# A change to a kernel

A Trainium2 kernel in Tile. Each change is traced through the code before it is run; then its result is given, and at the end why.

## The inputs

From the reference program:

~~~python
D_MODEL = 2048
BATCH = 1
SEQ = 512
DEPTH = 1
CHUNK = 64
N_MIXERS = 4
N_CONV_LAYERS = len(range(0, DEPTH, N_MIXERS))
N_POOL_LAYERS = len(range(1, DEPTH, N_MIXERS))
N_ATT_LAYERS = len(range(2, DEPTH, N_MIXERS))
N_SSM_LAYERS = len(range(3, DEPTH, N_MIXERS))
D_FF = 4 * D_MODEL
CONV_WIDTH = 3
POOL_WINDOWS = (2, 4, 8, 16)
N_POOL_GROUPS = len(POOL_WINDOWS)
POOL_GROUP = D_MODEL // N_POOL_GROUPS
ATT_HEAD_DIM = 128
ATT_HEADS = D_MODEL // ATT_HEAD_DIM
ATT_LEFT_CHUNKS = 8
ATT_PAD = ATT_LEFT_CHUNKS * CHUNK
ATT_BAND = ATT_PAD + CHUNK
REL_CLIP = 256
MASK_VALUE = -1e30
SSM_GROUP = 16
SSM_GROUPS = D_MODEL // SSM_GROUP
SSM_STATE = 64
SSM_BLOCK = 16
SSM_N_BLOCKS = SSM_GROUPS // SSM_BLOCK
DT_MIN = 1e-3
DT_MAX = 1e-1
RMS_EPS = 1e-6
kernel_name = 'interleaved_hybrid_streaming_encoder'
_drawn_inputs = setup_inputs
def setup_inputs(seed: int = 0) -> dict:
    key = jax.random.key(seed)
    ks = jax.random.split(key, 32)
    f32 = jnp.float32
    def nrm(k, shape, scale):
        return jax.random.normal(k, shape, f32) * scale
    nA, nB, nC, nD = N_CONV_LAYERS, N_POOL_LAYERS, N_ATT_LAYERS, N_SSM_LAYERS
    G, N = SSM_GROUPS, SSM_STATE
    inv_d = D_MODEL ** -0.5
    return {
        'x': nrm(ks[0], (BATCH, SEQ, D_MODEL), 1.0),
        'norm_mix': 1.0 + nrm(ks[1], (DEPTH, D_MODEL), 0.02),
        'norm_mlp': 1.0 + nrm(ks[2], (DEPTH, D_MODEL), 0.02),
        'mlp_w1': nrm(ks[3], (DEPTH, D_MODEL, D_FF), inv_d),
        'mlp_w2': nrm(ks[4], (DEPTH, D_FF, D_MODEL), D_FF ** -0.5),
        'conv_w_in': nrm(ks[5], (nA, D_MODEL, 3 * D_MODEL), inv_d),
        'conv_w': nrm(ks[6], (nA, CONV_WIDTH, D_MODEL), CONV_WIDTH ** -0.5),
        'conv_w_out': nrm(ks[7], (nA, D_MODEL, D_MODEL), inv_d),
        'pool_w_in': nrm(ks[8], (nB, D_MODEL, D_MODEL), inv_d),
        'pool_w_group': nrm(ks[9], (nB, N_POOL_GROUPS, POOL_GROUP, POOL_GROUP), POOL_GROUP ** -0.5),
        'pool_scale': 1.0 + nrm(ks[10], (nB, D_MODEL), 0.1),
        'att_w_qkv': nrm(ks[11], (nC, D_MODEL, 3 * D_MODEL), inv_d),
        'att_q_norm': 1.0 + nrm(ks[12], (nC, ATT_HEAD_DIM), 0.02),
        'att_k_norm': 1.0 + nrm(ks[13], (nC, ATT_HEAD_DIM), 0.02),
        'att_rel_bias': nrm(ks[14], (nC, ATT_HEADS, 2 * REL_CLIP + 1), 0.5),
        'att_w_out': nrm(ks[15], (nC, D_MODEL, D_MODEL), inv_d),
        'ssm_a_re': -0.5 + nrm(ks[16], (nD, G, N), 0.01),
        'ssm_a_im': math.pi * jnp.arange(N, dtype=f32) + nrm(ks[17], (nD, G, N), 0.01),
        'ssm_log_dt': jax.random.uniform(ks[18], (nD, G), f32, math.log(DT_MIN), math.log(DT_MAX)),
        'ssm_b_re': nrm(ks[19], (nD, G, N, SSM_GROUP), (2 * SSM_GROUP) ** -0.5),
        'ssm_b_im': nrm(ks[20], (nD, G, N, SSM_GROUP), (2 * SSM_GROUP) ** -0.5),
        'ssm_c_re': nrm(ks[21], (nD, G, SSM_GROUP, N), (2 * N) ** -0.5 * 4.0),
        'ssm_c_im': nrm(ks[22], (nD, G, SSM_GROUP, N), (2 * N) ** -0.5 * 4.0),
        'ssm_d': nrm(ks[23], (nD, D_MODEL), 1.0),
        'ssm_w_glu': nrm(ks[24], (nD, D_MODEL, 2 * D_MODEL), inv_d),
    }
def setup_inputs(seed=0):
    import zlib
    import numpy as np
    out = dict(_drawn_inputs(seed))
    spreads = {}
    factors = {'norm_mlp': 3.657}
    for name, (base, spread) in spreads.items():
        noise = np.random.default_rng([zlib.crc32(name.encode()), seed]).standard_normal(out[name].shape)
        drawn = base * np.exp(spread * noise) if base else spread * noise
        out[name] = __import__('jax').numpy.asarray(drawn.astype(out[name].dtype))
    for name, factor in factors.items():
        out[name] = (out[name] * factor).astype(out[name].dtype)
    return out
~~~

## The kernel

This version passes the check below.

~~~python
from contextlib import ExitStack
import concourse.bass as bass
import concourse.tile as tile
from concourse import mybir
from concourse.masks import make_identity
from concourse._compat import with_exitstack
F32 = mybir.dt.float32
F32R = mybir.dt.float32r
AF = mybir.ActivationFunctionType
ALU = mybir.AluOpType
P = 128
D = 2048
S = 512
DFF = 8192
KT = D // P
NP = KT // 2
HS = S // 2
GC = 256
XC = 512
NG = D // GC
NCH = DFF // D
QK = 4
WARM = 22
RING = 3
RMS_EPS = 1e-6
Y11, T1, T2, Y22, T3, Y21, T4 = range(7)
X11, S1, S2, S4, S3, X12, X22 = range(7)
@with_exitstack
def trunk_kernel(
    ctx: ExitStack,
    tc: tile.TileContext,
    x: bass.AP,
    norm_mix: bass.AP,
    norm_mlp: bass.AP,
    mlp_w1: bass.AP,
    mlp_w2: bass.AP,
    conv_w_in: bass.AP,
    conv_w: bass.AP,
    conv_w_out: bass.AP,
    out: bass.AP,
):
    nc = tc.nc
    x, out = x[0], out[0]
    w_in, w_out = conv_w_in[0], conv_w_out[0]
    w1, w2 = mlp_w1[0], mlp_w2[0]
    act, dve, pe = nc.scalar, nc.vector, nc.tensor
    dram = ctx.enter_context(tc.tile_pool(name="dram", bufs=1, space=bass.MemoryType.DRAM))
    cst = ctx.enter_context(tc.tile_pool(name="cst", bufs=1))
    wp = ctx.enter_context(tc.tile_pool(name="wp", bufs=2))
    psum = ctx.enter_context(tc.tile_pool(name="psum", bufs=8, space=bass.MemoryType.PSUM))
    x_res = dram.tile([NG, P, 2 * S], F32, name="x_res")
    x_mid = [dram.tile([NG, P, 2 * S], F32, name=f"x_mid{i}") for i in range(NCH)]
    t_mid = dram.tile([NP, P, 4, HS], F32, name="t_mid")
    hidden = [dram.tile([NP, P, 8, HS], F32, name=f"hidden{i}") for i in range(NCH)]
    cst.tile([P, 224], F32, name="lead")
    ident = cst.tile([P, P], F32, name="ident")
    ones = cst.tile([P, P], F32, name="ones")
    rows = cst.tile([5 * KT, P], F32, name="rows")
    par = cst.tile([P, P], F32, name="par")
    rbc = cst.tile([P, S], F32, name="rbc")
    ssq = cst.tile([P, S], F32, name="ssq")
    def gain(which, kt):
        return par[:, which * KT + kt : which * KT + kt + 1]
    def tap(i, kt):
        return par[:, (2 + i) * KT + kt : (2 + i) * KT + kt + 1]
    def split(hi, lo, src):
        act.copy(hi, src)
        dve.tensor_tensor(out=lo, in0=src, in1=hi.bitcast(F32), op=ALU.subtract)
    def bank():
        return psum.tile([P, S], F32, tag="acc", name="acc")
    def squares(xk, first, pool):
        if first:
            act.activation(ssq, xk, AF.Square)
        else:
            sq = pool.tile([P, S], F32, tag="sq", name="sq")
            act.activation(sq, xk, AF.Square)
            dve.tensor_tensor(out=ssq, in0=ssq, in1=sq, op=ALU.add)
    def token_factors(pool):
        total = bank()
        pe.matmul(total, ones, ssq, start=True, stop=True)
        m = pool.tile([P, S], F32, tag="sq", name="m")
        t = pool.tile([P, S], F32, tag="sq", name="t")
        dve.tensor_scalar(m, total, 1.0 / D, RMS_EPS, op0=ALU.mult, op1=ALU.add)
        act.activation(t, m, AF.Sqrt)
        dve.reciprocal(rbc, t)
        dve.tensor_tensor(out=t, in0=rbc, in1=rbc, op=ALU.mult)
        dve.tensor_tensor(out=t, in0=t, in1=m, op=ALU.mult)
        dve.tensor_scalar(t, t, -0.5, 1.5, op0=ALU.mult, op1=ALU.add)
        dve.tensor_tensor(out=rbc, in0=rbc, in1=t, op=ALU.mult)
    def load(w, r0, c0):
        r = wp.tile([P, KT, GC], F32, tag="r", name="r")
        for k in range(0, KT, QK):
            src = w[r0 + k * P : r0 + (k + QK) * P, c0 : c0 + GC]
            nc.sync.dma_start(r[:, k : k + QK, :], src.rearrange("(k p) c -> p k c", p=P))
        return r
    def operand(src, shape):
        hi = wp.tile(shape, F32R, tag="whi", name="whi", bufs=RING)
        lo = wp.tile(shape, F32R, tag="wlo", name="wlo", bufs=RING)
        split(hi, lo, src)
        return hi, lo
    def unit(acc, r, k0, a_hi, a_lo, k_first=False):
        hi, lo = operand(r[:, k0 : k0 + QK, :], [P, QK, GC])
        js, ks = range(2), range(QK)
        for j, k in [(j, k) for k in ks for j in js] if k_first else [(j, k) for j in js for k in ks]:
            cs = slice(j * P, (j + 1) * P)
            a, b = a_hi[:, k0 + k, :], a_lo[:, k0 + k, :]
            first, last = k0 + k == 0, k0 + k == KT - 1
            pe.matmul(acc[j], hi[:, k, cs], a, start=first, stop=False)
            pe.matmul(acc[j], hi[:, k, cs], b, start=False, stop=False)
            pe.matmul(acc[j], lo[:, k, cs], a, start=False, stop=last)
    def plain(w, c0, a_hi, a_lo):
        acc = [bank() for _ in range(2)]
        r = load(w, 0, c0)
        for k0 in range(0, KT, QK):
            unit(acc, r, k0, a_hi, a_lo)
        return acc
    def quarters(r):
        v = r.rearrange("p (k h) c -> p k h c", h=2)
        x11, x12, x21, x22 = v[:, :, 0, :P], v[:, :, 1, :P], v[:, :, 0, P:], v[:, :, 1, P:]
        shape = [P, NP, P]
        s_a = wp.tile(shape, F32, tag="s", name="s")
        s_b = wp.tile(shape, F32, tag="s", name="s")
        def tt(o, a, b, op=ALU.subtract):
            dve.tensor_tensor(out=o, in0=a, in1=b, op=op)
        tt(s_a, x21, x22, ALU.add)
        yield X11, operand(x11, shape)
        tt(s_b, s_a, x11)
        yield S1, operand(s_a, shape)
        yield S2, operand(s_b, shape)
        tt(s_a, x12, s_b)
        yield S4, operand(s_a, shape)
        tt(x21, x11, x21)
        yield S3, operand(x21, shape)
        yield X12, operand(x12, shape)
        yield X22, operand(x22, shape)
    def fast(r, forms, c):
        bx, by, bz = (bank()[:, :HS] for _ in range(3))
        sums = {X11: bx, S1: bz, S2: bx, S4: bz, S3: bx, X12: by, X22: bx}
        t0, t1 = slice(0, HS), slice(HS, S)
        for i, (hi, lo) in quarters(r):
            acc = sums[i]
            f_hi, f_lo = forms[i]
            for k in range(NP):
                first, last = k == 0 and i in (X11, S1, X12), k == NP - 1
                pe.matmul(acc, hi[:, k, :], f_hi[:, k, :], start=first, stop=False, skip_group_check=True)
                pe.matmul(acc, hi[:, k, :], f_lo[:, k, :], start=False, stop=False, skip_group_check=True)
                pe.matmul(acc, lo[:, k, :], f_hi[:, k, :], start=False, stop=last, skip_group_check=True)
            if i == X11:
                act.copy(c[:, 0, t0], acc)
            elif i == S1:
                act.copy(c[:, 1, t1], acc)
            elif i == S2:
                act.copy(c[:, 0, t1], acc)
            elif i == X22:
                act.copy(c[:, 1, t0], acc)
            else:
                o = {S4: c[:, 0, t1], S3: c[:, 1, t1], X12: c[:, 0, t0]}[i]
                dve.tensor_tensor(out=o, in0=acc, in1=o, op=ALU.add)
    def differences(q):
        for o, a, b in ((4, 1, 0), (5, 3, 4), (6, 3, 1), (7, 2, 5)):
            dve.tensor_tensor(out=q[:, o, :], in0=q[:, a, :], in1=q[:, b, :], op=ALU.subtract)
    PLACE = {Y11: 0, Y21: 2, Y22: 3, T1: 4, T2: 5, T3: 6, T4: 7}
    es_h = ExitStack()
    hp = es_h.enter_context(tc.tile_pool(name="hp", bufs=1))
    h_hi = hp.tile([P, KT, S], F32R, name="h_hi")
    h_lo = hp.tile([P, KT, S], F32R, name="h_lo")
    cw = es_h.enter_context(tc.tile_pool(name="cw", bufs=2))
    dve.memset(ones, 1.0)
    dve.memset(rows, 0.0)
    make_identity(nc, ident)
    act.dma_start(rows[:KT], norm_mix[0].rearrange("(k p) -> k p", p=P))
    act.dma_start(rows[KT : 2 * KT], norm_mlp[0].rearrange("(k p) -> k p", p=P))
    act.dma_start(rows[2 * KT :], conv_w[0].rearrange("t (k p) -> (t k) p", p=P))
    warm = bank()
    for _ in range(WARM):
        pe.matmul(warm[:, :P], ones, ones, start=True, stop=True)
    pc = bank()
    pe.transpose(pc[:, : 5 * KT], rows, ident[: 5 * KT, : 5 * KT])
    dve.tensor_copy(par[:, : 5 * KT], pc[:, : 5 * KT])
    parts = [D, 2 * D, 0]
    acc_n = [[bank() for _ in range(2)] for _ in range(2)]
    r_n = [wp.tile([P, KT, GC], F32, tag="r", name="r") for _ in range(2)]
    XK = XC // P
    with tc.tile_pool(name="xin", bufs=2, side="right", reuse_waits="tile") as xin:
        for c in range(D // XC):
            xn = xin.tile([P, S // P, XC], F32, tag="xn", name="xn")
            for b in range(S // P):
                nc.sync.dma_start(
                    xn[:, b, :], x[b * P : (b + 1) * P, c * XC : (c + 1) * XC]
                )
            for i in range(2):
                src = w_in[c * XC : (c + 1) * XC, parts[i] : parts[i] + GC]
                nc.sync.dma_start(
                    r_n[i][:, c * XK : (c + 1) * XK, :], src.rearrange("(k p) c -> p k c", p=P)
                )
            for j in range(0, XK, 2):
                xs = xin.tile([P, 2, S], F32, tag="xs", name="xs")
                for i in range(2):
                    kt = c * XK + j + i
                    pt = bank()
                    for b in range(S // P):
                        pe.transpose(
                            pt[:, b * P : (b + 1) * P], xn[:, b, (j + i) * P : (j + i + 1) * P], ident
                        )
                    act.activation(h_hi[:, kt, :], pt, AF.Copy, scale=gain(0, kt))
                    dve.scalar_tensor_tensor(
                        out=h_lo[:, kt, :], in0=pt, scalar=gain(0, kt),
                        in1=h_hi[:, kt, :].bitcast(F32), op0=ALU.mult, op1=ALU.subtract,
                    )
                    dve.tensor_copy(xs[:, i, :], pt)
                    squares(xs[:, i, :], kt == 0, cw)
                nc.sync.dma_start(x_res[(c * XK + j) // 2], xs.rearrange("p i t -> p (i t)"))
            for i in range(2):
                unit(acc_n[i], r_n[i], c * XK, h_hi, h_lo, k_first=c == 0)
        token_factors(cw)
    with tc.tile_pool(name="gp", bufs=1, side="right", reuse_waits="tile") as gp:
        g_hi = gp.tile([P, KT, S], F32R, name="g_hi")
        g_lo = gp.tile([P, KT, S], F32R, name="g_lo")
        pad = 16
        for n in range(NG):
            def part(i):
                if n == 0 and i < 2:
                    return acc_n[i]
                return plain(w_in, parts[i] + n * GC, h_hi, h_lo)
            acc_c = part(0)
            us = []
            for j in range(2):
                u = cw.tile([P, pad + S], F32, tag="u", name="u")
                dve.memset(u[:, pad - 2 : pad], 0.0)
                dve.tensor_tensor(out=u[:, pad:], in0=acc_c[j], in1=rbc, op=ALU.mult)
                us.append(u)
            acc_v = part(1)
            cvs = []
            for j in range(2):
                kt, u = n * 2 + j, us[j]
                cv = cw.tile([P, S], F32, tag="cv", name="cv")
                dve.tensor_tensor(out=cv, in0=acc_v[j], in1=rbc, op=ALU.mult)
                dve.tensor_tensor(out=u[:, pad:], in0=u[:, pad:], in1=cv, op=ALU.mult)
                act.activation(cv, u[:, pad - 2 : pad - 2 + S], AF.Copy, scale=tap(0, kt))
                for i in (1, 2):
                    dve.scalar_tensor_tensor(
                        out=cv, in0=u[:, pad - 2 + i : pad - 2 + i + S], scalar=tap(i, kt), in1=cv,
                        op0=ALU.mult, op1=ALU.add,
                    )
                dve.tensor_tensor(out=cv, in0=cv, in1=rbc, op=ALU.mult)
                cvs.append(cv)
            acc_b = part(2)
            for j in range(2):
                kt, cv = n * 2 + j, cvs[j]
                dve.tensor_tensor(out=cv, in0=acc_b[j], in1=cv, op=ALU.mult)
                split(g_hi[:, kt, :], g_lo[:, kt, :], cv)
        es_h.close()
        fa = ctx.enter_context(tc.tile_pool(name="fa", bufs=1, reuse_waits="tile"))
        def form(pool, i):
            return tuple(
                pool.tile([P, NP, HS], F32R, tag=f"f{n}{i}", name=f"f{n}") for n in ("hi", "lo")
            )
        forms = {i: form(fa, i) for i in (Y11, Y21, Y22)}
        with tc.tile_pool(name="ow", bufs=2, reuse_waits="tile") as ow:
            for n in range(NG):
                xt = ow.tile([P, 2, S], F32, tag="xt", name="xt")
                nc.sync.dma_start(xt.rearrange("p i t -> p (i t)"), x_res[n])
                acc = plain(w_out, n * GC, g_hi, g_lo)
                q = ow.tile([P, 8, HS], F32, tag="q", name="q")
                for j in range(2):
                    xk = xt[:, j, :]
                    dve.tensor_tensor(out=xk, in0=acc[j], in1=xk, op=ALU.add)
                    act.activation(
                        q[:, 2 * j : 2 * j + 2, :].rearrange("p h t -> p (h t)"), xk, AF.Copy,
                        scale=gain(1, 2 * n + j),
                    )
                nc.sync.dma_start(x_mid[0][n], xt.rearrange("p i t -> p (i t)"))
                for i in (Y11, Y21, Y22):
                    hi, lo = forms[i]
                    split(hi[:, n, :], lo[:, n, :], q[:, PLACE[i], :])
                differences(q)
                nc.sync.dma_start(t_mid[n], q[:, 4:, :])
                for j in range(2):
                    squares(xt[:, j, :], n + j == 0, ow)
    fb = ctx.enter_context(tc.tile_pool(name="fb", bufs=1, side="right", reuse_waits="tile"))
    home = {i: fa if i in (Y11, Y21, Y22) else fb for i in range(7)}
    def read(i, src, pool):
        f = pool.tile([P, NP, HS], F32, tag="q", name="f")
        nc.sync.dma_start(f, src.rearrange("k p t -> p k t"))
        made = form(home[i], i)
        split(*made, f)
        return made
    with tc.tile_pool(name="mw", bufs=2, reuse_waits="tile") as mw:
        for i, k in ((T1, 0), (T2, 1), (T3, 2), (T4, 3)):
            forms[i] = read(i, t_mid[:, :, k, :], mw)
        token_factors(mw)
        for n in range(DFF // GC):
            c = mw.tile([P, 2, S], F32, tag="c", name="c")
            fast(load(w1, 0, n * GC), forms, c)
            r = rbc.unsqueeze(1).to_broadcast([P, 2, S])
            dve.scalar_tensor_tensor(out=c, in0=c, scalar=0.0, in1=r, op0=ALU.max, op1=ALU.mult)
            q = mw.tile([P, 8, HS], F32, tag="q", name="q")
            act.activation(
                q[:, :4, :].rearrange("p q t -> p (q t)"), c.rearrange("p i t -> p (i t)"), AF.Square
            )
            differences(q)
            nc.sync.dma_start(hidden[n // NP][n % NP], q)
    with tc.tile_pool(name="vw", bufs=2, reuse_waits="tile") as vw:
        def finish(n, c):
            o = vw.tile([P, S // P, GC], F32, tag="o", name="o", bufs=1)
            for b in range(0, S // P, 2):
                pt = bank()
                for i in range(2):
                    for j in range(2):
                        pe.transpose(
                            pt[:, i * GC + j * P : i * GC + (j + 1) * P],
                            c[:, j, (b + i) * P : (b + i + 1) * P], ident,
                        )
                act.copy(o[:, b : b + 2, :].rearrange("p b c -> p (b c)"), pt)
            act.dma_start(out[:, n * GC : (n + 1) * GC].rearrange("(b p) c -> p b c", p=P), o)
        done = None
        for ch in range(NCH):
            for i in range(7):
                forms[i] = read(i, hidden[ch][:, :, PLACE[i], :], vw)
            for n in range(NG):
                xt = vw.tile([P, 2, S], F32, tag="xt", name="xt")
                nc.sync.dma_start(xt.rearrange("p i t -> p (i t)"), x_mid[ch][n])
                c = vw.tile([P, 2, S], F32, tag="c", name="c")
                fast(load(w2, ch * D, n * GC), forms, c)
                dve.tensor_tensor(out=c, in0=c, in1=xt, op=ALU.add)
                if ch < NCH - 1:
                    nc.sync.dma_start(x_mid[ch + 1][n], c.rearrange("p i t -> p (i t)"))
                else:
                    if done:
                        finish(*done)
                    done = n, c
        finish(*done)
_INS = [
    "x", "norm_mix", "norm_mlp", "mlp_w1", "mlp_w2", "conv_w_in", "conv_w", "conv_w_out",
]
_OUTS = [((1, S, D), "float32")]
def kernel(**inputs):
    import numpy as _np
    import concourse.bacc as _bacc
    import concourse.tile as _tile
    from concourse import mybir as _mybir
    from concourse.bass_utils import run_bass_kernel_spmd as _run
    nc = _bacc.Bacc("TRN2", target_bir_lowering=False, num_devices=1, dynamic_dma_scratch_size=1024)
    arrays, args = {}, []
    for name in _INS:
        a = _np.ascontiguousarray(inputs[name])
        arrays[f"in_{name}_dram"] = a
        args.append(nc.dram_tensor(f"in_{name}_dram", a.shape, _mybir.dt.from_np(a.dtype), kind="ExternalInput").ap())
    for i, (shape, dtype) in enumerate(_OUTS):
        dt = _mybir.dt.from_np(_np.dtype(dtype))
        args.append(nc.dram_tensor(f"out_{i}_dram", shape, dt, kind="ExternalOutput").ap())
    with _tile.TileContext(nc) as tc:
        trunk_kernel(tc, *args)
    r = _run(nc, [arrays], core_ids=[0])
    got = tuple(r.results[0][f"out_{i}_dram"] for i in range(len(_OUTS)))
    return got[0]
~~~

## The check

Each version is built for the chip and then run in the instruction-level simulator with its race detector on. The run must end, and the outputs must be finite and agree with the reference within bounds. A version can fail by a data race, a semaphore race, a deadlock, NaN or inf, wrong values, a read of memory that it has not written, or a refusal by the build. The simulator fills memory that was never written with NaN and refuses most reads of bytes that still belong to an earlier tile. Tile gives a tile its slot at its first write; tiles of one tag take their slots in the order in which the code first writes them, while other ready work may be reordered; a deadlock over slots is found when the kernel is built.

## Change 1, to the kernel above

~~~diff
--- before.py
+++ after.py
@@ -22,8 +22,11 @@
 QK = 4
 WARM = 22
 RING = 3
+LEAD = 2
 RMS_EPS = 1e-6
-Y11, T1, T2, Y22, T3, Y21, T4 = range(7)
+Y11, T1, T2, Y22, T3, Y21, T4, Y12 = range(8)
+PLACE = {Y11: 0, Y12: 1, Y21: 2, Y22: 3, T1: 4, T2: 5, T3: 6, T4: 7}
+HOME = {Y11: 0, Y12: 1, T1: 1, Y21: 2, Y22: 3}
 X11, S1, S2, S4, S3, X12, X22 = range(7)
 @with_exitstack
 def trunk_kernel(
@@ -50,15 +53,23 @@
     psum = ctx.enter_context(tc.tile_pool(name="psum", bufs=8, space=bass.MemoryType.PSUM))
     x_res = dram.tile([NG, P, 2 * S], F32, name="x_res")
     x_mid = [dram.tile([NG, P, 2 * S], F32, name=f"x_mid{i}") for i in range(NCH)]
-    t_mid = dram.tile([NP, P, 4, HS], F32, name="t_mid")
+    gated = dram.tile([NP, P, 8, HS], F32, name="gated")
+    normed = dram.tile([NP, P, 8, HS], F32, name="normed")
     hidden = [dram.tile([NP, P, 8, HS], F32, name=f"hidden{i}") for i in range(NCH)]
-    cst.tile([P, 224], F32, name="lead")
     ident = cst.tile([P, P], F32, name="ident")
     ones = cst.tile([P, P], F32, name="ones")
-    rows = cst.tile([5 * KT, P], F32, name="rows")
     par = cst.tile([P, P], F32, name="par")
     rbc = cst.tile([P, S], F32, name="rbc")
     ssq = cst.tile([P, S], F32, name="ssq")
+    cst.tile([P, 80], F32, name="ahead")
+    quart = [cst.tile([P, 4, NP, HS], F32R, name=f"q_{n}") for n in ("hi", "lo")]
+    sums = [cst.tile([P, 2, NP, HS], F32R, name=f"t_{n}") for n in ("hi", "lo")]
+    cst.tile([P, 16], F32, name="behind")
+    last_sum = [cst.tile([P, NP, HS], F32R, name=f"u_{n}") for n in ("hi", "lo")]
+    def form(i):
+        if i == T4:
+            return last_sum
+        return [quart[n][:, HOME[i]] if i in HOME else sums[n][:, i == T3] for n in range(2)]
     def gain(which, kt):
         return par[:, which * KT + kt : which * KT + kt + 1]
     def tap(i, kt):
@@ -68,18 +79,10 @@
         dve.tensor_tensor(out=lo, in0=src, in1=hi.bitcast(F32), op=ALU.subtract)
     def bank():
         return psum.tile([P, S], F32, tag="acc", name="acc")
-    def squares(xk, first, pool):
-        if first:
-            act.activation(ssq, xk, AF.Square)
-        else:
-            sq = pool.tile([P, S], F32, tag="sq", name="sq")
-            act.activation(sq, xk, AF.Square)
-            dve.tensor_tensor(out=ssq, in0=ssq, in1=sq, op=ALU.add)
-    def token_factors(pool):
+    def token_factors(tile):
         total = bank()
         pe.matmul(total, ones, ssq, start=True, stop=True)
-        m = pool.tile([P, S], F32, tag="sq", name="m")
-        t = pool.tile([P, S], F32, tag="sq", name="t")
+        m, t = tile("m"), tile("t")
         dve.tensor_scalar(m, total, 1.0 / D, RMS_EPS, op0=ALU.mult, op1=ALU.add)
         act.activation(t, m, AF.Sqrt)
         dve.reciprocal(rbc, t)
@@ -98,22 +101,17 @@
         lo = wp.tile(shape, F32R, tag="wlo", name="wlo", bufs=RING)
         split(hi, lo, src)
         return hi, lo
-    def unit(acc, r, k0, a_hi, a_lo, k_first=False):
-        hi, lo = operand(r[:, k0 : k0 + QK, :], [P, QK, GC])
+    def plain_operand(r, k0):
+        return operand(r[:, k0 : k0 + QK, :], [P, QK, GC])
+    def plain_products(acc, w, k0, k_first):
+        hi, lo = w
         js, ks = range(2), range(QK)
         for j, k in [(j, k) for k in ks for j in js] if k_first else [(j, k) for j in js for k in ks]:
-            cs = slice(j * P, (j + 1) * P)
-            a, b = a_hi[:, k0 + k, :], a_lo[:, k0 + k, :]
-            first, last = k0 + k == 0, k0 + k == KT - 1
-            pe.matmul(acc[j], hi[:, k, cs], a, start=first, stop=False)
+            cs, kt = slice(j * P, (j + 1) * P), k0 + k
+            a, b = (quart[i][:, kt % 2 * 2 : kt % 2 * 2 + 2, kt // 2, :] for i in range(2))
+            pe.matmul(acc[j], hi[:, k, cs], a, start=kt == 0, stop=False)
             pe.matmul(acc[j], hi[:, k, cs], b, start=False, stop=False)
-            pe.matmul(acc[j], lo[:, k, cs], a, start=False, stop=last)
-    def plain(w, c0, a_hi, a_lo):
-        acc = [bank() for _ in range(2)]
-        r = load(w, 0, c0)
-        for k0 in range(0, KT, QK):
-            unit(acc, r, k0, a_hi, a_lo)
-        return acc
+            pe.matmul(acc[j], lo[:, k, cs], a, start=False, stop=kt == KT - 1)
     def quarters(r):
         v = r.rearrange("p (k h) c -> p k h c", h=2)
         x11, x12, x21, x22 = v[:, :, 0, :P], v[:, :, 1, :P], v[:, :, 0, P:], v[:, :, 1, P:]
@@ -122,66 +120,250 @@
         s_b = wp.tile(shape, F32, tag="s", name="s")
         def tt(o, a, b, op=ALU.subtract):
             dve.tensor_tensor(out=o, in0=a, in1=b, op=op)
-        tt(s_a, x21, x22, ALU.add)
-        yield X11, operand(x11, shape)
-        tt(s_b, s_a, x11)
-        yield S1, operand(s_a, shape)
-        yield S2, operand(s_b, shape)
-        tt(s_a, x12, s_b)
-        yield S4, operand(s_a, shape)
-        tt(x21, x11, x21)
-        yield S3, operand(x21, shape)
-        yield X12, operand(x12, shape)
-        yield X22, operand(x22, shape)
-    def fast(r, forms, c):
-        bx, by, bz = (bank()[:, :HS] for _ in range(3))
-        sums = {X11: bx, S1: bz, S2: bx, S4: bz, S3: bx, X12: by, X22: bx}
+        add = {
+            S1: lambda: tt(s_a, x21, x22, ALU.add),
+            S2: lambda: tt(s_b, s_a, x11),
+            S4: lambda: tt(s_a, x12, s_b),
+            S3: lambda: tt(x21, x11, x21),
+        }
+        src = {X11: x11, S1: s_a, S2: s_b, S4: s_a, S3: x21, X12: x12, X22: x22}
+        return add, {i: lambda t=t: operand(t, shape) for i, t in src.items()}
+    def differences(q):
+        def tt(o, a, b):
+            dve.tensor_tensor(out=q[:, o, :], in0=q[:, a, :], in1=q[:, b, :], op=ALU.subtract)
+        tt(slice(4, 8, 2), slice(1, 4, 2), slice(0, 2))
+        tt(5, 3, 4)
+        tt(7, 2, 5)
+    cur=[0]
+    steps = []
+    between = {}
+    def at(i, fn, *args):
+        between.setdefault(i, []).append((fn, args))
+    loads = []
+    def new_block(w, r0, c0, n):
+        box = {"start": len(steps), "end": len(steps) + n}
+        at(loads[-2]["end"] - LEAD - 1 if len(loads) > 1 else -1, lambda: box.update(r=load(w, r0, c0)))
+        loads.append(box)
+        return box
+    def tile_c(box):
+        box["c"] = mw.tile([P, 2, S], F32, tag="c", name="c")
+        return box["c"]
+    def plain(w, r0, c0):
+        box = new_block(w, r0, c0, KT // QK)
+        def multiply(op, k0):
+            if k0 == 0:
+                box["acc"] = [bank() for _ in range(2)]
+            plain_products(box["acc"], op, k0, k_first=True)
+        def out(k0):
+            if k0 == KT - QK:
+                c = tile_c(box)
+                for j in range(2):
+                    act.copy(c[:, j, :], box["acc"][j])
+        for k0 in range(0, KT, QK):
+            steps.append((
+                lambda: None,
+                lambda k0=k0: plain_operand(box["r"], k0),
+                lambda op, k0=k0: multiply(op, k0),
+                lambda k0=k0: out(k0),
+            ))
+        return box
+    def fast(w, r0, c0, late=False):
+        box = new_block(w, r0, c0, 7)
         t0, t1 = slice(0, HS), slice(HS, S)
-        for i, (hi, lo) in quarters(r):
-            acc = sums[i]
-            f_hi, f_lo = forms[i]
+        def add(i):
+            if "made" not in box:
+                box["made"] = quarters(box["r"])
+            box["made"][0].get(i, lambda: None)()
+        def multiply(op, i):
+            if i == X11:
+                bx, by, bz = (bank()[:, :HS] for _ in range(3))
+                box["acc"] = {X11: bx, S1: bz, S2: bx, S4: bz, S3: bx, X12: by, X22: bx}
+            acc = box["acc"][i]
+            hi, lo = op
+            f_hi, f_lo = form(i)
             for k in range(NP):
                 first, last = k == 0 and i in (X11, S1, X12), k == NP - 1
                 pe.matmul(acc, hi[:, k, :], f_hi[:, k, :], start=first, stop=False, skip_group_check=True)
                 pe.matmul(acc, hi[:, k, :], f_lo[:, k, :], start=False, stop=False, skip_group_check=True)
                 pe.matmul(acc, lo[:, k, :], f_hi[:, k, :], start=False, stop=last, skip_group_check=True)
-            if i == X11:
-                act.copy(c[:, 0, t0], acc)
-            elif i == S1:
-                act.copy(c[:, 1, t1], acc)
-            elif i == S2:
-                act.copy(c[:, 0, t1], acc)
-            elif i == X22:
-                act.copy(c[:, 1, t0], acc)
+        def out(i):
+            acc = box["acc"][i]
+            c = tile_c(box) if i == X11 else box["c"]
+            o = {
+                X11: c[:, 0, t0], S1: c[:, 1, t1], S2: c[:, 0, t1], S4: c[:, 0, t1],
+                S3: c[:, 1, t1], X12: c[:, 0, t0], X22: c[:, 1, t0],
+            }[i]
+            if i in (S4, S3, X12):
+                dve.tensor_tensor(out=o, in0=acc, in1=o, op=ALU.add)
             else:
-                o = {S4: c[:, 0, t1], S3: c[:, 1, t1], X12: c[:, 0, t0]}[i]
-                dve.tensor_tensor(out=o, in0=acc, in1=o, op=ALU.add)
-    def differences(q):
-        for o, a, b in ((4, 1, 0), (5, 3, 4), (6, 3, 1), (7, 2, 5)):
-            dve.tensor_tensor(out=q[:, o, :], in0=q[:, a, :], in1=q[:, b, :], op=ALU.subtract)
-    PLACE = {Y11: 0, Y21: 2, Y22: 3, T1: 4, T2: 5, T3: 6, T4: 7}
-    es_h = ExitStack()
-    hp = es_h.enter_context(tc.tile_pool(name="hp", bufs=1))
-    h_hi = hp.tile([P, KT, S], F32R, name="h_hi")
-    h_lo = hp.tile([P, KT, S], F32R, name="h_lo")
-    cw = es_h.enter_context(tc.tile_pool(name="cw", bufs=2))
-    dve.memset(ones, 1.0)
-    dve.memset(rows, 0.0)
-    make_identity(nc, ident)
-    act.dma_start(rows[:KT], norm_mix[0].rearrange("(k p) -> k p", p=P))
-    act.dma_start(rows[KT : 2 * KT], norm_mlp[0].rearrange("(k p) -> k p", p=P))
-    act.dma_start(rows[2 * KT :], conv_w[0].rearrange("t (k p) -> (t k) p", p=P))
-    warm = bank()
-    for _ in range(WARM):
-        pe.matmul(warm[:, :P], ones, ones, start=True, stop=True)
-    pc = bank()
-    pe.transpose(pc[:, : 5 * KT], rows, ident[: 5 * KT, : 5 * KT])
-    dve.tensor_copy(par[:, : 5 * KT], pc[:, : 5 * KT])
+                act.copy(o, acc)
+        for i in (X11, X12, S1, S2, S4, S3, X22) if late else range(7):
+            steps.append((
+                lambda i=i: add(i),
+                lambda i=i: box["made"][1][i](),
+                lambda op, i=i: multiply(op, i),
+                lambda i=i: out(i),
+            ))
+        return box
+    def tile_q(name):
+        print("Q", name, cur[0]);
+        return mw.tile([P, 8, HS], F32, tag="q", name=name, bufs=3)
+    def tile_x(name="xt"):
+        print("X", name, cur[0]);
+        return mw.tile([P, 2, 16 + S], F32, tag="xt", name=name)
+    def fetch(box, src, i):
+        box[i] = tile_q("f")
+        nc.sync.dma_start(box[i], src[:, :, PLACE[i], :].rearrange("k p t -> p k t"))
+    def settle(box, i):
+        split(*form(i), box.pop(i))
+    def fetch_pairs(box, src, k, n):
+        box[k] = tile_q("f")
+        for i in range(n):
+            nc.sync.dma_start(box[k][:, 4 * i : 4 * i + 4, :], src[k + i, :, :4, :])
+    def settle_pairs(box, k, n):
+        f = box.pop(k).rearrange("p (k q) t -> p q k t", q=4)[:, :, :n, :]
+        split(*(quart[i][:, :, k : k + n, :] for i in range(2)), f)
+    def settle_last(box):
+        split(*(quart[i][:, :, NP - 1, :] for i in range(2)), box["q"][:, :4, :])
+    def pass_over(last, first, src):
+        s, f, box = last["start"], first["start"], {}
+        at(s - 2, fetch_pairs, box, src, 0, 2)
+        at(s, fetch_pairs, box, src, 2, 2)
+        at(s + 1, settle_pairs, box, 0, 2)
+        at(s + 1, fetch_pairs, box, src, 4, 2)
+        at(s + 2, settle_pairs, box, 2, 2)
+        at(s + 3, settle_pairs, box, 4, 2)
+        at(s + 3, fetch_pairs, box, src, 6, 1)
+        at(f, settle_pairs, box, 6, 1)
+        at(f, settle_last, last)
+        box = {}
+        at(f + 1, fetch, box, src, T2)
+        at(f + 2, fetch, box, src, T3)
+        at(f + 3, settle, box, T2)
+        at(f + 3, fetch, box, src, T1)
+        at(f + 3, settle, box, T3)
+        at(f + 3, fetch, box, src, T4)
+        at(f + 4, settle, box, T1)
+        at(f + 6, settle, box, T4)
+    def exchange(start, src, reads):
+        box = {}
+        for i in range(7):
+            at(start + reads[i], fetch, box, src, i)
+        for i, t in enumerate((2, 3, 4, 6, 9, 10, 11)):
+            at(start + t, settle, box, i)
+    wide = lambda t: t.unsqueeze(1).to_broadcast([P, 2, S])
+    flat = lambda t: t.rearrange("p i t -> p (i t)")
+    def tt(o, a, b, op):
+        dve.tensor_tensor(out=o, in0=a, in1=b, op=op)
+    def keep(box, dst):
+        nc.sync.dma_start(dst, box["q"])
+    def conv(n, box_c, box_v, d):
+        e = box_v["end"]
+        def product():
+            u = box_v["u"] = tile_x("u")
+            dve.memset(u[:, :, 14:16], 0.0)
+            tt(box_v["c"], box_c["c"], box_v["c"], ALU.mult)
+            tt(u[:, :, 16:], box_v["c"], wide(ssq), ALU.mult)
+        def taps():
+            u = box_v["u"]
+            cv = box_v["cv"] = tile_x("cv")[:, :, :S]
+            for j in range(2):
+                act.activation(cv[:, j, :], u[:, j, 14 : 14 + S], AF.Copy, scale=tap(0, 2 * n + j))
+                for i in (1, 2):
+                    dve.scalar_tensor_tensor(
+                        out=cv[:, j, :], in0=u[:, j, 14 + i : 14 + i + S], scalar=tap(i, 2 * n + j),
+                        in1=cv[:, j, :], op0=ALU.mult, op1=ALU.add,
+                    )
+        at(e + d, product)
+        at(e + d + 1, taps)
+    def gate(n, box_v, box, d):
+        def product():
+            q = box["q"] = tile_q("q")
+            tt(box["c"], box["c"], box_v["cv"], ALU.mult)
+            tt(q[:, :4, :].rearrange("p (i h) t -> p i (h t)", h=2), box["c"], wide(rbc), ALU.mult)
+        at(box["end"] + d, product)
+        at(box["end"] + d, lambda: differences(box["q"]))
+        at(box["end"] + d + 1, keep, box, gated[n])
+    def residual(n, box, d):
+        def fetch_x():
+            box["x"] = tile_x()[:, :, :S]
+            nc.sync.dma_start(box["x"], x_res[n].rearrange("p (i t) -> p i t", i=2))
+        def product():
+            q, xt = tile_q("q"), box["x"]
+            box["q"] = q
+            tt(xt, box["c"], xt, ALU.add)
+            for j in range(2):
+                act.activation(
+                    q[:, 2 * j : 2 * j + 2, :].rearrange("p h t -> p (h t)"), xt[:, j, :], AF.Copy,
+                    scale=gain(1, 2 * n + j),
+                )
+            differences(q)
+        def rest():
+            xt, c = box["x"], box["c"]
+            nc.sync.dma_start(x_mid[0][n].rearrange("p (i t) -> p i t", i=2), xt)
+            act.activation(c, xt, AF.Square)
+            for j in range(2):
+                if n + j == 0:
+                    tt(ssq, c[:, 0, :], c[:, 1, :], ALU.add)
+                elif n:
+                    tt(ssq, ssq, c[:, j, :], ALU.add)
+        at(box["start"] + 1, fetch_x)
+        at(box["end"] + d, product)
+        at(box["end"] + d + 1, keep, box, normed[n])
+        at(box["end"] + d + 1, rest)
+    def squared_relu(n, box):
+        def product():
+            c = box["c"]
+            q = box["q"] = tile_q("q")
+            dve.scalar_tensor_tensor(out=c, in0=c, scalar=0.0, in1=wide(rbc), op0=ALU.max, op1=ALU.mult)
+            act.activation(q[:, :4, :].rearrange("p q t -> p (q t)"), flat(c), AF.Square)
+        at(box["end"] + 2, product)
+        at(box["end"] + 3, lambda: differences(box["q"]))
+        at(box["end"] + 4, keep, box, hidden[n // NP][n % NP])
+    def add_up(ch, n, box):
+        def fetch_x():
+            box["x"] = tile_x()[:, :, :S]
+            nc.sync.dma_start(box["x"], x_mid[ch][n].rearrange("p (i t) -> p i t", i=2))
+        def product():
+            tt(box["c"], box["c"], box["x"], ALU.add)
+        def finish():
+            c = box["c"]
+            o = tile_q("o").rearrange("p a t -> p (a t)")[:, : S // P * GC]
+            o = o.rearrange("p (b c) -> p b c", b=S // P)
+            for b in range(0, S // P, 2):
+                pt = bank()
+                for i in range(2):
+                    for j in range(2):
+                        pe.transpose(
+                            pt[:, i * GC + j * P : i * GC + (j + 1) * P],
+                            c[:, j, (b + i) * P : (b + i + 1) * P], ident,
+                        )
+                act.copy(o[:, b : b + 2, :].rearrange("p b c -> p (b c)"), pt)
+            nc.sync.dma_start(out[:, n * GC : (n + 1) * GC].rearrange("(b p) c -> p b c", p=P), o)
+        at(box["start"] + 2, fetch_x)
+        at(box["end"] + 2, product)
+        if ch < NCH - 1:
+            at(box["end"] + 3, lambda: nc.sync.dma_start(x_mid[ch + 1][n], flat(box["c"])))
+        else:
+            at(box["end"] + 4, finish)
     parts = [D, 2 * D, 0]
-    acc_n = [[bank() for _ in range(2)] for _ in range(2)]
-    r_n = [wp.tile([P, KT, GC], F32, tag="r", name="r") for _ in range(2)]
-    XK = XC // P
-    with tc.tile_pool(name="xin", bufs=2, side="right", reuse_waits="tile") as xin:
+    with tc.tile_pool(name="xin", bufs=2) as xin:
+        rows = xin.tile([5 * KT, P], F32, name="rows", bufs=1)
+        dve.memset(ones, 1.0)
+        dve.memset(rows, 0.0)
+        make_identity(nc, ident)
+        act.dma_start(rows[:KT], norm_mix[0].rearrange("(k p) -> k p", p=P))
+        act.dma_start(rows[KT : 2 * KT], norm_mlp[0].rearrange("(k p) -> k p", p=P))
+        act.dma_start(rows[2 * KT :], conv_w[0].rearrange("t (k p) -> (t k) p", p=P))
+        warm = bank()
+        for _ in range(WARM):
+            pe.matmul(warm[:, :P], ones, ones, start=True, stop=True)
+        pc = bank()
+        pe.transpose(pc[:, : 5 * KT], rows, ident[: 5 * KT, : 5 * KT])
+        dve.tensor_copy(par[:, : 5 * KT], pc[:, : 5 * KT])
+        acc_n = [[bank() for _ in range(2)] for _ in range(2)]
+        r_n = [wp.tile([P, KT, GC], F32, tag="r", name="r") for _ in range(2)]
+        XK = XC // P
         for c in range(D // XC):
             xn = xin.tile([P, S // P, XC], F32, tag="xn", name="xn")
             for b in range(S // P):
@@ -202,134 +384,125 @@
                         pe.transpose(
                             pt[:, b * P : (b + 1) * P], xn[:, b, (j + i) * P : (j + i + 1) * P], ident
                         )
-                    act.activation(h_hi[:, kt, :], pt, AF.Copy, scale=gain(0, kt))
+                    hi, lo = (quart[n][:, 2 * i : 2 * i + 2, kt // 2, :] for n in range(2))
+                    pt = pt.rearrange("p (h t) -> p h t", h=2)
+                    act.activation(hi, pt, AF.Copy, scale=gain(0, kt))
                     dve.scalar_tensor_tensor(
-                        out=h_lo[:, kt, :], in0=pt, scalar=gain(0, kt),
-                        in1=h_hi[:, kt, :].bitcast(F32), op0=ALU.mult, op1=ALU.subtract,
+                        out=lo, in0=pt, scalar=gain(0, kt), in1=hi.bitcast(F32),
+                        op0=ALU.mult, op1=ALU.subtract,
                     )
-                    dve.tensor_copy(xs[:, i, :], pt)
-                    squares(xs[:, i, :], kt == 0, cw)
-                nc.sync.dma_start(x_res[(c * XK + j) // 2], xs.rearrange("p i t -> p (i t)"))
+                    dve.tensor_copy(xs[:, i, :].rearrange("p (h t) -> p h t", h=2), pt)
+                    if kt == 0:
+                        act.activation(ssq, xs[:, i, :], AF.Square)
+                    else:
+                        sq = xin.tile([P, S], F32, tag="sq", name="sq")
+                        act.activation(sq, xs[:, i, :], AF.Square)
+                        tt(ssq, ssq, sq, ALU.add)
+                nc.sync.dma_start(x_res[(c * XK + j) // 2], flat(xs))
             for i in range(2):
-                unit(acc_n[i], r_n[i], c * XK, h_hi, h_lo, k_first=c == 0)
-        token_factors(cw)
-    with tc.tile_pool(name="gp", bufs=1, side="right", reuse_waits="tile") as gp:
-        g_hi = gp.tile([P, KT, S], F32R, name="g_hi")
-        g_lo = gp.tile([P, KT, S], F32R, name="g_lo")
-        pad = 16
+                plain_products(acc_n[i], plain_operand(r_n[i], c * XK), c * XK, k_first=c == 0)
+        token_factors(lambda name: xin.tile([P, S], F32, tag="sq", name=name))
+        tt(ssq, rbc, rbc, ALU.mult)
+    mw = ctx.enter_context(tc.tile_pool(name="mw", bufs=2, reuse_waits="tile"))
+    def early():
+        for i in range(2):
+            c = tile_c(boxes[i])
+            for j in range(2):
+                act.copy(c[:, j, :], acc_n[i][j])
+    def normed_quarter(box, i):
+        for k in range(NP):
+            act.activation(box[i][:, k, :], box[i][:, k, :], AF.Copy, scale=gain(0, 2 * k + (i in (Y21, Y22))))
+    boxes = [{"end": 0}, {"end": 0}]
+    at(0, early)
+    trios = []
+    for n in range(NG):
+        trio = []
+        for i in range(3):
+            if n == 0 and i < 2:
+                trio.append(boxes[i])
+            elif (n, i) in ((0, 2), (1, 0), (NG - 1, 2)):
+                trio.append(plain(w_in, 0, parts[i] + n * GC))
+            else:
+                trio.append(fast(w_in, 0, parts[i] + n * GC, late=(n, i) == (1, 1)))
+            if i == 1:
+                conv(n, *trio, 0 if n in (0, NG - 1) else 2)
+        gate(n, *trio[1:], 0 if n in (0, NG - 1) else 2)
+    in_last = trio[2]
+    x_q = x_res.rearrange("n p (q t) -> n p q t", q=4)
+    hb = {}
+    def fetch_h(i):
+        hb[i] = tile_q("f")
+        nc.sync.dma_start(hb[i], x_q[:, :, PLACE[i], :].rearrange("k p t -> p k t"))
+    def difference(o, a, b):
+        tt(hb[o], hb[a], hb[b], ALU.subtract)
+    def settle_h(i, o):
+        split(*form(o), hb.pop(i))
+    at(0, fetch_h, Y12)
+    at(0, fetch_h, Y11)
+    at(1, normed_quarter, hb, Y12)
+    at(1, normed_quarter, hb, Y11)
+    at(1, fetch_h, Y22)
+    at(2, difference, Y11, Y12, Y11)
+    at(2, normed_quarter, hb, Y22)
+    at(3, difference, Y12, Y22, Y12)
+    at(3, settle_h, Y12, T3)
+    at(4, difference, Y22, Y22, Y11)
+    at(5, fetch_h, Y21)
+    at(5, lambda: split(*form(T2), hb[Y22]))
+    at(7, normed_quarter, hb, Y21)
+    at(8, settle_h, Y11, T1)
+    at(9, difference, Y21, Y21, Y22)
+    at(10, settle_h, Y21, T4)
+    at(in_last["start"] - 9, fetch_h, Y12)
+    at(in_last["start"] - 6, normed_quarter, hb, Y12)
+    at(in_last["start"] - 4, settle_h, Y12, Y12)
+    for n in range(NG):
+        if n in (0, NG - 1):
+            box = plain(w_out, 0, n * GC)
+        else:
+            box = fast(w_out, 0, n * GC, late=n == 1)
+        if n == 0:
+            pass_over(in_last, box, gated)
+        if n == NG - 1:
+            back = {}
+            at(box["start"] - 8, fetch, back, gated, Y12)
+            at(box["start"] - 4, settle, back, Y12)
+        residual(n, box, 0 if n >= NG - 2 else 2)
+    for n in range(DFF // GC):
+        last, box = box, fast(w1, 0, n * GC, late=n == 1) if n else plain(w1, 0, n * GC)
+        if n == 0:
+            pass_over(last, box, normed)
+            at(box["start"] + 2, token_factors, lambda name: tile_x(name)[:, 0, :S])
+        if n == DFF // GC - 1:
+            exchange(box["start"], hidden[0], (-2, -1, 2, 3, 4, 5, 6))
+        squared_relu(n, box)
+    for ch in range(NCH):
+        if ch:
+            exchange(box["start"], hidden[ch], (-2, -1, 0, 2, 3, 4, 6))
         for n in range(NG):
-            def part(i):
-                if n == 0 and i < 2:
-                    return acc_n[i]
-                return plain(w_in, parts[i] + n * GC, h_hi, h_lo)
-            acc_c = part(0)
-            us = []
-            for j in range(2):
-                u = cw.tile([P, pad + S], F32, tag="u", name="u")
-                dve.memset(u[:, pad - 2 : pad], 0.0)
-                dve.tensor_tensor(out=u[:, pad:], in0=acc_c[j], in1=rbc, op=ALU.mult)
-                us.append(u)
-            acc_v = part(1)
-            cvs = []
-            for j in range(2):
-                kt, u = n * 2 + j, us[j]
-                cv = cw.tile([P, S], F32, tag="cv", name="cv")
-                dve.tensor_tensor(out=cv, in0=acc_v[j], in1=rbc, op=ALU.mult)
-                dve.tensor_tensor(out=u[:, pad:], in0=u[:, pad:], in1=cv, op=ALU.mult)
-                act.activation(cv, u[:, pad - 2 : pad - 2 + S], AF.Copy, scale=tap(0, kt))
-                for i in (1, 2):
-                    dve.scalar_tensor_tensor(
-                        out=cv, in0=u[:, pad - 2 + i : pad - 2 + i + S], scalar=tap(i, kt), in1=cv,
-                        op0=ALU.mult, op1=ALU.add,
-                    )
-                dve.tensor_tensor(out=cv, in0=cv, in1=rbc, op=ALU.mult)
-                cvs.append(cv)
-            acc_b = part(2)
-            for j in range(2):
-                kt, cv = n * 2 + j, cvs[j]
-                dve.tensor_tensor(out=cv, in0=acc_b[j], in1=cv, op=ALU.mult)
-                split(g_hi[:, kt, :], g_lo[:, kt, :], cv)
-        es_h.close()
-        fa = ctx.enter_context(tc.tile_pool(name="fa", bufs=1, reuse_waits="tile"))
-        def form(pool, i):
-            return tuple(
-                pool.tile([P, NP, HS], F32R, tag=f"f{n}{i}", name=f"f{n}") for n in ("hi", "lo")
-            )
-        forms = {i: form(fa, i) for i in (Y11, Y21, Y22)}
-        with tc.tile_pool(name="ow", bufs=2, reuse_waits="tile") as ow:
-            for n in range(NG):
-                xt = ow.tile([P, 2, S], F32, tag="xt", name="xt")
-                nc.sync.dma_start(xt.rearrange("p i t -> p (i t)"), x_res[n])
-                acc = plain(w_out, n * GC, g_hi, g_lo)
-                q = ow.tile([P, 8, HS], F32, tag="q", name="q")
-                for j in range(2):
-                    xk = xt[:, j, :]
-                    dve.tensor_tensor(out=xk, in0=acc[j], in1=xk, op=ALU.add)
-                    act.activation(
-                        q[:, 2 * j : 2 * j + 2, :].rearrange("p h t -> p (h t)"), xk, AF.Copy,
-                        scale=gain(1, 2 * n + j),
-                    )
-                nc.sync.dma_start(x_mid[0][n], xt.rearrange("p i t -> p (i t)"))
-                for i in (Y11, Y21, Y22):
-                    hi, lo = forms[i]
-                    split(hi[:, n, :], lo[:, n, :], q[:, PLACE[i], :])
-                differences(q)
-                nc.sync.dma_start(t_mid[n], q[:, 4:, :])
-                for j in range(2):
-                    squares(xt[:, j, :], n + j == 0, ow)
-    fb = ctx.enter_context(tc.tile_pool(name="fb", bufs=1, side="right", reuse_waits="tile"))
-    home = {i: fa if i in (Y11, Y21, Y22) else fb for i in range(7)}
-    def read(i, src, pool):
-        f = pool.tile([P, NP, HS], F32, tag="q", name="f")
-        nc.sync.dma_start(f, src.rearrange("k p t -> p k t"))
-        made = form(home[i], i)
-        split(*made, f)
-        return made
-    with tc.tile_pool(name="mw", bufs=2, reuse_waits="tile") as mw:
-        for i, k in ((T1, 0), (T2, 1), (T3, 2), (T4, 3)):
-            forms[i] = read(i, t_mid[:, :, k, :], mw)
-        token_factors(mw)
-        for n in range(DFF // GC):
-            c = mw.tile([P, 2, S], F32, tag="c", name="c")
-            fast(load(w1, 0, n * GC), forms, c)
-            r = rbc.unsqueeze(1).to_broadcast([P, 2, S])
-            dve.scalar_tensor_tensor(out=c, in0=c, scalar=0.0, in1=r, op0=ALU.max, op1=ALU.mult)
-            q = mw.tile([P, 8, HS], F32, tag="q", name="q")
-            act.activation(
-                q[:, :4, :].rearrange("p q t -> p (q t)"), c.rearrange("p i t -> p (i t)"), AF.Square
-            )
-            differences(q)
-            nc.sync.dma_start(hidden[n // NP][n % NP], q)
-    with tc.tile_pool(name="vw", bufs=2, reuse_waits="tile") as vw:
-        def finish(n, c):
-            o = vw.tile([P, S // P, GC], F32, tag="o", name="o", bufs=1)
-            for b in range(0, S // P, 2):
-                pt = bank()
-                for i in range(2):
-                    for j in range(2):
-                        pe.transpose(
-                            pt[:, i * GC + j * P : i * GC + (j + 1) * P],
-                            c[:, j, (b + i) * P : (b + i + 1) * P], ident,
-                        )
-                act.copy(o[:, b : b + 2, :].rearrange("p b c -> p (b c)"), pt)
-            act.dma_start(out[:, n * GC : (n + 1) * GC].rearrange("(b p) c -> p b c", p=P), o)
-        done = None
-        for ch in range(NCH):
-            for i in range(7):
-                forms[i] = read(i, hidden[ch][:, :, PLACE[i], :], vw)
-            for n in range(NG):
-                xt = vw.tile([P, 2, S], F32, tag="xt", name="xt")
-                nc.sync.dma_start(xt.rearrange("p i t -> p (i t)"), x_mid[ch][n])
-                c = vw.tile([P, 2, S], F32, tag="c", name="c")
-                fast(load(w2, ch * D, n * GC), forms, c)
-                dve.tensor_tensor(out=c, in0=c, in1=xt, op=ALU.add)
-                if ch < NCH - 1:
-                    nc.sync.dma_start(x_mid[ch + 1][n], c.rearrange("p i t -> p (i t)"))
-                else:
-                    if done:
-                        finish(*done)
-                    done = n, c
-        finish(*done)
+            box = fast(w2, ch * D, n * GC)
+            add_up(ch, n, box)
+    def extra(i):
+        cur[0]=i
+        for fn, args in between.get(i, ()):
+            fn(*args)
+    with tc.manual_schedule():
+        extra(-1)
+        made = []
+        for i in range(-LEAD - 1, len(steps)):
+            if i >= 0:
+                steps[i][2](made.pop(0))
+            if i >= 1:
+                steps[i - 1][3]()
+            if i + LEAD + 1 < len(steps):
+                steps[i + LEAD + 1][0]()
+            if 0 <= i + LEAD < len(steps):
+                made.append(steps[i + LEAD][1]())
+            if i >= 0:
+                extra(i)
+        steps[-1][3]()
+        for i in range(len(steps), max(between) + 1):
+            extra(i)
 _INS = [
     "x", "norm_mix", "norm_mlp", "mlp_w1", "mlp_w2", "conv_w_in", "conv_w", "conv_w_out",
 ]
~~~

### Trace

1. The diff, in order.
 - Constants: `LEAD`, `Y12`, `PLACE`, `HOME`.
 - DRAM: `t_mid` becomes `gated` and `normed`.
 - SBUF: `quart`, `sums`, `last_sum` replace `h_hi`, `g_hi`, `fa`, `fb`; `rows` moves to `xin`.
 - `token_factors` takes a tile maker. `unit` splits into operand and products. `quarters` returns lambdas. `differences` merges two subtractions.
 - `steps`/`between` tables hold operand, multiply, output and extras. `plain` and `fast` fill them, `fast` with a `late` order.
 - Pool `mw`: tags `c` (2 slots), `q` (3), `xt` (2). Conv, gate, residual, squared relu and final addition become extras.
 - The last loop emits everything under `tc.manual_schedule()`.

2. Does SBUF fit? Bytes per partition:
 - `cst`: 3×512 + 2×2048 + 320 + 65536 + 32768 + 64 + 16384 = 120704.
 - `wp`: 32768 + 12288 + 12288 + 8192 = 65536.
 - `mw`: `c` 8192, `q` 24576, `xt` 2×4224 = 8448, together 41216.
 The sum is 227456. The Trainium skill's SBUF page gives 224 KiB = 229376 active; less the kernel's scratch of 1024, 228352 remain. It fits, by at most 896. With `xin` (29184) in place of `mw` it is 215424.

3. Step numbers. The first block, (0,2), is plain: 0-3. (1,0) is plain: 4-7. (1,1) is fast and late: 8-14. (1,2) is fast: 15-21. Each middle n takes 21 steps, so n=2 is 22-42. For n=7: 127-133, 134-140, plain 141-144. `w_out` is 145-194, `w1` 195-415, `w2` 416-639.

4. Do `r`, `whi` and `s` rotate safely? Block m loads after `loads[-2]["end"] - 3`, where the last operand of block m-2 has just been made. At iteration i the product of step i is issued before operand i+2, so three `whi` slots suffice. `s_a` is rewritten by S4's addition one iteration after S1's operand read it. In the late order the same distance holds. These close.

5. Do the first forms arrive in time? T3 is settled at 3, T2 at 5, T1 at 8, T4 at 10. Plain block (1,0) uses the `Y12` place through step 7, and T1, which shares it, is written after step 8. S1 of the late block runs at step 10 and X22 at 14. The order is right.

6. Does `q` exceed three slots? Y12 and Y11 are fetched at 0 and Y22 at 1. Y12 is consumed at 3. The gate's q appears at 4 and is kept at 5, and Y21 is fetched later in 5. At the pass over `gated`, fetches at 139, 141, 142 and 144 meet settles at 142, 143, 144 and 145; the gate's q comes at 145. At most three are live in both places.

7. Does `pass_over` overwrite pairs still in use? Step 141 uses pairs 0 and 1, rewritten at 142; step 142 uses 2 and 3, rewritten at 143; step 144 uses 6 and 7, rewritten at 145. Step 148 then reads the new 6 and 7. `keep` of `gated[7]` is registered ahead of the T2 fetch at 146. Closed by list order.

8. Does `c` exceed its two slots? Each `fast` takes its c in `out(X11)`, issued by `steps[i - 1][3]()` one iteration after its first step. For n=1:
 - box_c is plain, 4-7; its c is first written at iteration 8.
 - box_v is 8-14; its c is first written at iteration 9.
 - the third block starts at 15; its c is first written at iteration 16, inside the loop body before `extra(16)`.
 - `conv` runs at `e + d` = 15 + 2 = 17 and holds `tt(box_v["c"], box_c["c"], box_v["c"], ALU.mult)`.
 So at iteration 16 both older c tiles are still to be read, and the third tile needs one of their two slots.

9. Can the product overtake that write? The ScalarE instruction at 16 is `act.copy(o, acc)` for X11. It waits for box_c's c, whose last reader is the VectorE product emitted at 17. After it in iteration 16, operand 18 is made: `act.copy(hi, src)` on ScalarE, then VectorE's `lo`, which reads `hi`. The PSUM page calls the ScalarE and VectorE queues strict FIFO. In emitted order the `hi` copy stands behind the blocked copy, `lo` stands behind `hi`, and the product at 17 stands behind `lo`. The chain is copy at 16 → product at 17 → `lo` at 16 → `hi` at 16 → copy at 16, a cycle. `manual_schedule` is not defined in the printed lines; its name and the hand interleaving indicate that code order is kept.

10. Is this a single accident? For n=2 the third block starts at 36, its c is written at 37, and the product comes at 38: the same cycle. For n=7, d=0 puts the product at 141 while the plain block takes c at 145, so that one closes. n=0 also closes: the product is at 0 and the third c at 4. The phases with one block per result hold two c tiles at most, since `product` at end+2 and `rest` at end+3 precede the c taken at end+8.

11. Are the late sums read at the right moment? The normal order has S3 (`bx`), X12 (`by`), X22 (`bx`), so `out(S3)` follows X12's products. The late order ends S3, X22, both on `bx`. In iteration 14 X22's products are emitted first, then `out(S3)` adds `bx` to `c[:, 1, t1]`. That half then carries X22·T4, which the kernel's formula leaves out of it. The late block with n=1 in `w_out` would put this error into the residual. Wrong values would follow if the run got that far.

12. PSUM: three banks per fast block, two blocks overlapping, six; `acc_n` leaves at 0. No shortage.

13. Weighing. The `c` cycle arises in the first middle trio and is met when slots are assigned, before any value exists. The late-order error is certain numerically but needs a kernel that builds. The forecast is a deadlock over the `c` slots, with wrong values as the alternative if the scheduler may move the product ahead.

Verdict before the run: it deadlocks (chance of passing: 2 in 100).

### Result

The version deadlocked.

~~~text
DeadlockException: Deadlock detected!
Tile r_1318 (needed by I-1319, InstDMACopy from kernel.py::97) is waiting for a slot of tag 'r' (without tag= or offset=, a tile's tag is its name) of pool 'wp' (bufs=2); all of that tag's slots are held by r_1089, r_854.
Tile c_1211 (needed by I-1212, InstTensorCopy from kernel.py::199) is waiting for a slot of tag 'c' (without tag= or offset=, a tile's tag is its name) of pool 'mw' (bufs=2); all of that tag's slots are held by c_955, c_989.
If the tiles on a line above must be live at the same time, raise bufs= for their tag or give some of them another tag.
  line 525, in kernel: with _tile.TileContext(nc) as tc:
~~~

## Trying a fix

Steps 8 to 10 found it: c_1211 is the third block's tile at 16; c_955 and c_989 await the product at 17; r_1318 waits behind. A third `c` slot exceeds the at most 896 spare bytes, so conv gets d=0. Step 11's late S3 is mended too.

~~~diff
--- before.py
+++ after.py
@@ -182,4 +182,6 @@
             hi, lo = op
             f_hi, f_lo = form(i)
+            if late and i == X22:
+                out(S3)
             for k in range(NP):
                 first, last = k == 0 and i in (X11, S1, X12), k == NP - 1
@@ -203,5 +205,5 @@
                 lambda i=i: box["made"][1][i](),
                 lambda op, i=i: multiply(op, i),
-                lambda i=i: out(i),
+                lambda i=i: None if late and i == S3 else out(i),
             ))
         return box
@@ -426,5 +428,5 @@
                 trio.append(fast(w_in, 0, parts[i] + n * GC, late=(n, i) == (1, 1)))
             if i == 1:
-                conv(n, *trio, 0 if n in (0, NG - 1) else 2)
+                conv(n, *trio, 0)
         gate(n, *trio[1:], 0 if n in (0, NG - 1) else 2)
     in_last = trio[2]
~~~

The product now stands at 15, after the last output of box_v and before the copy at 16, so both older `c` tiles are free; n=2 to 6 follow alike. In late blocks S3 leaves `bx` before X22 adds to it, at the price of a TensorE wait on VectorE, without a cycle. No space is added. The `q` fetches of `exchange`, registered ahead of the settles that free their slots, are the main remaining risk. Chance of passing: 80 in 100.

The patched version passed the check.

The patch cures the deadlock: the build ends and the check passes, though the patched version was not run on a chip. All of `conv` for n=1 to 6 now runs two iterations earlier, giving up the place that `2` chose. The `exchange` fetches caused no deadlock. The two hunks for S3 make TensorE wait in late blocks; no run tested them alone, so their need rests on the code.

## Why change 1 failed

The deciding rule comes from the message: a tile waits while all slots of its tag are held. The times come from the code, whose emitted order each engine's queue keeps. Before the change nothing of this kind could arise here: the convolution read `acc_c[j]` and `acc_v[j]` from PSUM into `u` and `cv` of pool `cw`, and each later `c` belonged to one block, written and used within its own turn of the loop or, in the last chunk, read by `finish` one turn later, so that two slots were enough.

On a chip. The build stops while the instructions are being ordered, so no program exists and nothing reaches a chip.

The trace in hindsight. The forecast was right, and steps 8 and 9 decided it.

Recounted and correct: 227456 bytes with at most 896 to spare, the step ranges up to 639, and 37 against 38 for n=2.

The figures at the end of step 10 do not hold for every block. In `w_out` the blocks n=6 and n=7 have `product` at end and `rest` at end+1, and after n=7 the next two `c` tiles are taken at end+4 and end+5; in the last chunk `finish` reads `c` at end+4. Its bound of two `c` tiles in these phases stands.

Step 9 leaned on a guess about `manual_schedule`; the stopped build bears out that the product was not moved ahead.

Step 11's second fault is real in the code, but the failing order of outputs was never run: S3 and X22 both use `bx`, and X22's products are emitted before `out(S3)`. The patched version does not have it, since `out(S3)` is emitted ahead of X22's products in late blocks.

To carry over. When a change spreads a kernel over numbered steps in a fixed order, list for each tag the iteration of every tile's first write and last read, for the middle groups as well as the first and last. Where a first write that exceeds `bufs` is emitted before the read that frees its slot, check that this read does not itself stand behind that write, through queue order or data. Some fetches of `exchange` are emitted before the settles that free their slots, and they only wait, because those settles do not stand behind them.
